# A change to a kernel

A Trainium2 kernel in raw Bass. Each change is traced through the code before it is run; then its result is given, and at the end why.

## The inputs

From the reference program:

~~~python
D_MODEL = 2048
BATCH = 1
SEQ = 256
DEPTH = 2
RET_HEADS = 4
RET_HEAD_DIM = D_MODEL // 8
RET_V_DIM = D_MODEL // 8
RET_W = RET_HEADS * RET_HEAD_DIM
RET_VW = RET_HEADS * RET_V_DIM
RET_CHUNK = 128
ROPE_BASE = 10000.0
LRU_W = D_MODEL // 2
LRU_BLOCKS = 8
LRU_BW = LRU_W // LRU_BLOCKS
LRU_CONV = 4
LRU_C = 8.0
MOBA_HEADS = 16
MOBA_HEAD_DIM = D_MODEL // MOBA_HEADS
MOBA_W = MOBA_HEADS * MOBA_HEAD_DIM
MOBA_BLOCK = 256
MOBA_TOPK = 3
MOBA_QCHUNK = 32
REL_BUCKETS = 32
REL_MAX_DIST = 128
D_FF = 11 * D_MODEL // 4
FFN_CONV = 3
EPS = 1e-6
EV_IN = 3 * RET_W + RET_VW + 2 * LRU_W
EV_CAT = RET_VW + LRU_W
OD_IN = 3 * MOBA_W
kernel_name = "hybrid_retention_rglru_moba_convffn"
_drawn_inputs = setup_inputs
def setup_inputs(seed: int = 0) -> dict:
    key = jax.random.key(seed)
    ks = jax.random.split(key, 24)
    ne = (DEPTH + 1) // 2
    no = DEPTH // 2
    f32 = jnp.float32
    def nrm(k, shape, fan):
        return jax.random.normal(k, shape, f32) * (fan ** -0.5)
    def gain(k, shape):
        return 1.0 + 0.02 * jax.random.normal(k, shape, f32)
    def small(k, shape):
        return 0.01 * jax.random.normal(k, shape, f32)
    u = jax.random.uniform(ks[11], (ne, LRU_W), f32, minval=0.9, maxval=0.999)
    p = u ** (1.0 / LRU_C)
    lam = jnp.log(p) - jnp.log1p(-p)
    return {
        "x": jax.random.normal(ks[0], (BATCH, SEQ, D_MODEL), f32),
        "norm_mix": gain(ks[1], (DEPTH, D_MODEL)),
        "norm_ffn": gain(ks[2], (DEPTH, D_MODEL)),
        "ev_w_in": nrm(ks[3], (ne, D_MODEL, EV_IN), D_MODEL),
        "ret_norm": gain(ks[4], (ne, RET_VW)),
        "lru_conv_w": nrm(ks[5], (ne, LRU_CONV, LRU_W), LRU_CONV),
        "lru_conv_b": small(ks[6], (ne, LRU_W)),
        "lru_w_a": nrm(ks[7], (ne, LRU_BLOCKS, LRU_BW, LRU_BW), LRU_BW),
        "lru_b_a": small(ks[8], (ne, LRU_W)),
        "lru_w_i": nrm(ks[9], (ne, LRU_BLOCKS, LRU_BW, LRU_BW), LRU_BW),
        "lru_b_i": small(ks[10], (ne, LRU_W)),
        "lru_lambda": lam,
        "ev_w_out": nrm(ks[12], (ne, EV_CAT, D_MODEL), EV_CAT),
        "od_w_in": nrm(ks[13], (no, D_MODEL, OD_IN), D_MODEL),
        "q_norm": gain(ks[14], (no, MOBA_HEAD_DIM)),
        "k_norm": gain(ks[15], (no, MOBA_HEAD_DIM)),
        "od_w_out": nrm(ks[16], (no, MOBA_W, D_MODEL), MOBA_W),
        "rel_bias": 0.1 * jax.random.normal(ks[17], (REL_BUCKETS, MOBA_HEADS), f32),
        "ffn_w_up": nrm(ks[18], (DEPTH, D_MODEL, 2 * D_FF), D_MODEL),
        "ffn_conv_w": nrm(ks[19], (DEPTH, FFN_CONV, 2 * D_FF), FFN_CONV),
        "ffn_conv_b": small(ks[20], (DEPTH, 2 * D_FF)),
        "ffn_w_down": nrm(ks[21], (DEPTH, D_FF, D_MODEL), D_FF),
    }
def setup_inputs(seed=0):
    import zlib
    import numpy as np
    out = dict(_drawn_inputs(seed))
    spreads = {}
    factors = {'norm_ffn': 2.71,
     'ret_norm': 6.013,
     'lru_conv_b': 2.689,
     'lru_b_a': 64.0,
     'lru_b_i': 54.247,
     'q_norm': 8.0,
     'k_norm': 8.0,
     'rel_bias': 26.333,
     'ffn_conv_b': 5.542}
    for name, (base, spread) in spreads.items():
        noise = np.random.default_rng([zlib.crc32(name.encode()), seed]).standard_normal(out[name].shape)
        drawn = base * np.exp(spread * noise) if base else spread * noise
        out[name] = __import__('jax').numpy.asarray(drawn.astype(out[name].dtype))
    for name, factor in factors.items():
        out[name] = (out[name] * factor).astype(out[name].dtype)
    return out
~~~

## The kernel

This version passes the check below. Parts that the changes do not touch are left out, as marked.

~~~python
import numpy as np
import concourse.bass as bass
from concourse import mybir
F32, F32R = mybir.dt.float32, mybir.dt.float32r
ALU, ACT, AX = mybir.AluOpType, mybir.ActivationFunctionType, mybir.AxisListType
P = 128
D = 2048
S = 256
KT = D // P
D_FF = 11 * D // 4
FT = D_FF // P
NB = 512
BT = NB // P
CT = 2
RING = 4
KC = KT // CT
# ... lines 17 to 22 left out
HEADS, HEAD_DIM = 16, 128
REL_BUCKETS, REL_MAX_DIST = 32, 128
# ... lines 25 to 32 left out
    PARAM_AT[_name] = N_PARAMS
    N_PARAMS += _n
EVEN_BLOCKS = [("xl", 0, 4096), ("xl", 1, 4608), ("gl", 0, 5120), ("gl", 1, 5632),
               ("q", 0, 0), ("k", 0, 1024), ("v", 0, 2048), ("g", 0, 3072),
# ... lines 37 to 42 stand in the diff
    def __init__(self, layer):
        self.layer = layer
        self.n_in = layer * LAYER_BLOCKS
        self.n_out = self.n_in + INB
        self.n_up = self.n_out + OUTB
        self.n_down = self.n_up + 2 * PAIRS
        self.q_in = layer * LAYER_TURNS
# ... lines 50 to 53 left out
        self.cross_in = layer * (10 + OUTB + 2 * PAIRS + OUTB)
# ... lines 55 to 57 left out
        self.normed_in = layer * (10 + 2 * PAIRS)
# ... lines 59 to 61 left out
        self.eng, self.sem, self.base, self.n = eng, sem, 0, 0
# ... lines 63 to 69 left out
def build(nc, x_t, params, w_gates, rope, decay, rel_bias, buckets, identity,
# ... lines 71 to 73 left out
    phases = (Phase(0), Phase(1))
# ... lines 75 to 82 left out
    w_hi, _ = place("w_hi", [P, RING, CT, NB], F32R)
    w_lo, _ = place("w_lo", [P, RING, CT, NB], F32R)
    x_res, _ = place("x_res", [P, KT, S])
    xs, _ = place("xs", [P, KT, 2, S], F32R)
# ... lines 87 to 92 left out
    rstd, _ = place("rstd", [P, S + 2])
# ... lines 94 to 97 left out
    small, _ = place("small", [P, 4, 8])
# ... lines 99 to 116 left out
    rv, rv_at = work("rv", [P, 2, NB])
# ... lines 118 to 127 left out
    av, _ = work("av", [P, 2, 2, NB])
# ... lines 129 to 131 left out
    rel_ext, _ = place("rel_ext", [P, HEADS], F32, act_at)
    bucket_t, _ = place("bucket_t", [P, 3 * P], F32, act_at + 64)
    line, _ = place("line", [P, 3 * P], F32, act_at + 64 + 3 * P * 4)
    bias_line = nc.dram_tensor("bias_line", (HEADS, 3 * P), F32, kind="Internal").ap()
    ps = nc.alloc_psum_tensor("ps", [P, 8, NB], F32)
    def sem(name):
        return nc.alloc_semaphore(name)
    landed = [sem(f"landed{s}") for s in range(RING)]
    hi_ready, lo_ready, chunk_used = sem("hi_ready"), sem("lo_ready"), sem("chunk_used")
    cross_copied, acc_drained, normed = sem("cross_copied"), sem("acc_drained"), sem("normed")
    x_loaded = [sem(f"x_loaded{j}") for j in range(4)]
    const_loaded, work_loaded = sem("const_loaded"), sem("work_loaded")
    consts_set = sem("consts_set")
# ... lines 145 to 150 left out
    lam_abs, lam_exp, lru_c_ready = sem("lam_abs"), sem("lam_exp"), sem("lru_c_ready")
    line_done, line_copied, line_stored = sem("line_done"), sem("line_copied"), sem("line_stored")
# ... lines 153 to 155 left out
    gates_done, gates_read, lru_tanh, lru_sqrt = sem("gates_done"), sem("gates_read"), sem("lru_tanh"), sem("lru_sqrt")
    mix_prod, mix_hi, mix_lo = sem("mix_prod"), sem("mix_hi"), sem("mix_lo")
    rot_ready, gate_silu = sem("rot_ready"), sem("gate_silu")
    ret_scored, ret_s_ready, ret_out = sem("ret_scored"), sem("ret_s_ready"), sem("ret_out")
    ret_squared, ret_copied, ret_summed, ret_rsq, ret_stat_read = (
        sem("ret_squared"), sem("ret_copied"), sem("ret_summed"), sem("ret_rsq"), sem("ret_stat_read"))
# ... lines 162 to 165 left out
    turned, turned_copied, pv_done = sem("turned"), sem("turned_copied"), sem("pv_done")
# ... lines 167 to 170 left out
    def tiles(bank, n=4):
# ... lines 172 to 178 left out
    def _(sp):
        def load(w, q, c, cols, rows):
            s = c % RING
            turn = q + c // RING
            if not (isinstance(turn, int) and turn == 0):
                sp.wait_ge(lo_ready, RING * (turn - 1) + s + 1)
            src = w[rows * CT * P:(rows + 1) * CT * P, cols].rearrange("(t p) n -> p t n", p=P)
            sp.dma_start(raw[:, s, :, :], src).then_inc(landed[s], 16)
        for ph in phases:
# ... lines 188 to 202 left out
    def _(pool):
        nc.gpsimd.memset(ones[:, :], 1.0).then_inc(consts_set, 1)
        pool.wait_ge(consts_set, 1)
        nc.gpsimd.memset(rel_ext[REL_BUCKETS:REL_BUCKETS + 1, :], MASKED).then_inc(consts_set, 1)
        pool.wait_ge(line_copied, 1)
        pool.dma_start(bias_line[:, :], line[0:HEADS, :]).then_inc(line_stored, 16)
        pool.wait_ge(line_stored, 16)
        pool.wait_ge(chunk_used, RING * LAYER_TURNS)
        hankel = bass.AP(bias_line.tensor, 0, [[1, P], [3 * P, HEADS], [1, S]])
        pool.dma_start(bias[:, :, :], hankel).then_inc(bias_loaded, 16)
        for b in range(OUTB):
            pool.wait_ge(acc_drained, phases[1].n_down + b + 1)
# ... lines 215 to 217 left out
    def _(eng):
        act_f = nc.scalar.activation
        step = Steps(eng, act_step)
        for j in range(4):
            eng.dma_start(x_res[:, j * BT:(j + 1) * BT, :], x_t[:, j * BT:(j + 1) * BT, :]).then_inc(x_loaded[j], 16)
            if j == 0:
                eng.dma_start(par[:, :], params).then_inc(const_loaded, 16)
        eng.dma_start(rel_ext[0:REL_BUCKETS, :], rel_bias).then_inc(work_loaded, 16)
        eng.dma_start(bucket_t[0:REL_BUCKETS + 1, :], buckets).then_inc(work_loaded, 16)
        eng.dma_start(gates_w[:, :, :, :], w_gates).then_inc(work_loaded, 16)
        eng.dma_start(rope_t[:, :, :], rope).then_inc(work_loaded, 16)
        eng.dma_start(decay_t[:, :, :], decay).then_inc(work_loaded, 16)
        eng.dma_start(ident[:, :], identity).then_inc(work_loaded, 16)
        def split(q, c):
            s, turn = c % RING, q + c // RING
            eng.wait_ge(landed[s], 16 * (turn + 1))
            if not (isinstance(turn, int) and turn == 0):
                eng.wait_ge(chunk_used, RING * (turn - 1) + s + 1)
            act_f(w_hi[:, s, :, :], raw[:, s, :, :], ACT.Copy).then_inc(hi_ready, 1)
        def copy_cross(n, used, group):
            eng.wait_ge(chunk_used, used)
            if not (isinstance(n, int) and n == 0):
                eng.wait_ge(acc_drained, n)
            act_f(cross[:, :, :], ps[:, 4 * group:4 * group + 4, S:2 * S], ACT.Copy).then_inc(cross_copied, 1)
        def split_x(j, norm):
            for t in range(j * BT, (j + 1) * BT):
                ins = act_f(xs[:, t, 0, :], x_res[:, t, :], ACT.Copy, scale=param("gain", norm * KT + t))
            ins.then_inc(xs_hi, 1)
            if j or norm:
                eng.wait_ge(ss_added, 4 * norm + j)
            act_f(buf_g[:, :, :], x_res[:, j * BT:(j + 1) * BT, :], ACT.Square).then_inc(squared, 1)
        def residual(stage, j, n, used, group, norm):
            if stage == 2:
                copy_cross(n, used, group)
            if stage == 3 and norm is not None:
                eng.wait_ge(acc_drained, n + 1)
                split_x(j, norm)
        def stats(norm):
            eng.wait_ge(stat_read, norm + 1)
            act_f(stat_y, stat_v, ACT.Abs_reciprocal_sqrt).then_inc(stat_rsq, 1)
        def mlp_post(stage, ph, half, j, last=None):
            n, k = ph.n_up + 2 * j + half, ph.layer * 2 * PAIRS + 2 * j + half
            buf = buf_v if half else buf_g
            if stage == 2:
                copy_cross(n, chunk_end(ph.q_up + 4 * j + 2 * half, KC - 1), half)
            if stage == 3:
                eng.wait_ge(normed, ph.normed_up + 2 * j + half + 1)
                for t in range(BT):
                    w = conv_at(ph.layer, FFN_TAPS - 1, half, j, t)
                    b = conv_b_at(ph.layer, half, j, t)
                    ins = act_f(buf[:, t, :], h[:, t, :], ACT.Identity, scale=w, bias=b)
                ins.then_inc(tap_first, 1)
            if stage == 6 and half == 0:
                eng.wait_ge(conv_done, k + 1)
                act_f(buf_g[:, :, :], buf_g[:, :, :], ACT.Gelu_apprx_tanh).then_inc(gelu_done, 1)
            if stage == 7 and half == 1:
                g = ph.layer * PAIRS + j
                eng.wait_ge(prod_ready, g + 1)
                act_f(act[:, bass.ds(j * BT, BT), 0, :], buf_v[:, :, :], ACT.Copy).then_inc(act_hi, 1)
# ... lines 277 to 282 left out
        def lru_conv_first(half):
            eng.wait_ge(normed, half + 1)
            for t in range(BT):
                k = half * BT + t
                ins = act_f(xc[:, k, :], h[:, t, :], ACT.Identity, scale=param("lru_conv_w", (LRU_TAPS - 1) * 8 + k),
# ... lines 288 to 302 stand in the diff
                    c = half * BT + t
                    ins = act_f(lru_t[:, t, :], buf_g[:, t, :], ACT.Tanh, scale=lru_c[:, c:c + 1])
                ins.then_inc(lru_tanh, 1)
        def lru_root(half):
            eng.wait_ge(lru_tanh, half + 1)
            act_f(buf_g[:, :, :], lru_t[:, :, :], ACT.Sqrt, scale=-1.0).then_inc(lru_sqrt, 1)
        def mix_split(k, first_tile, src):
# ... lines 310 to 312 left out
            act_f(act[:, first_tile:first_tile + BT, 0, :], src, ACT.Copy).then_inc(mix_hi, 1)
        def gelu_branch(half):
            eng.wait_ge(normed, 3 + half)
            act_f(gl_gelu[:, half * BT:(half + 1) * BT, :], h[:, :, :], ACT.Gelu_apprx_tanh).then_inc(gelu_gl, 1)
        def silu_gate(grp):
            eng.wait_ge(normed, (7, 10)[grp])
            act_f(ret_gate[:, :, :], h[:, :, :], ACT.Silu).then_inc(gate_silu, 1)
        def ret_square(grp):
            eng.wait_ge(ret_out, grp + 1)
            act_f(ret_sq[:, :, :], tiles(6), ACT.Square).then_inc(ret_squared, 1)
        def ret_rsqrt(grp):
            eng.wait_ge(ret_stat_read, grp + 1)
            act_f(buf_g[:, 0:2, :], buf_g[:, 2:4, :], ACT.Abs_reciprocal_sqrt).then_inc(ret_rsq, 1)
        def qk_square(i, is_k):
            src = ak if is_k else aq
            eng.wait_ge(normed, phases[1].normed_in + 2 * i + is_k + 1)
            act_f(att_sq[:, :, :], src[:, i % 2, :, :], ACT.Square).then_inc(qk_squared, 1)
        def qk_rsqrt(i, is_k):
            eng.wait_ge(qk_stat_read, 2 * i + is_k + 1)
            act_f(buf_g[:, :, :], buf_v[:, :, :], ACT.Abs_reciprocal_sqrt).then_inc(qk_rsq, 1)
        def exps(i):
            eng.wait_ge(negmax_ready, i + 1)
            for b in range(BT):
                for r, part in enumerate((slice(0, P), slice(P, 3 * P))):
                    k = 2 * b + r
                    ins = act_f(probs[:, b, part], probs[:, b, part], ACT.Exp, bias=small[:, 1, k:k + 1],
                                accum_out=small[:, 2, k:k + 1])
            ins.then_inc(exp_done, 1)
        def copy_turned(i):
            eng.wait_ge(turned, i + 1)
            act_f(probs_t[:, :, :], ps[:, 4:8, 0:3 * P], ACT.Copy).then_inc(turned_copied, 1)
        def att_split(i):
            eng.wait_ge(pv_done, i + 1)
            act_f(act[:, i * BT:(i + 1) * BT, 0, :], tiles(4), ACT.Copy).then_inc(mix_hi, 1)
# ... lines 347 to 353 stand in the diff
                lru_gates(stage, (2, 5).index(b))
            if b in (3, 6) and stage == 4:
                lru_root((3, 6).index(b))
            if b in (4, 7) and stage == 6:
                half = (4, 7).index(b)
                mix_split(half, 8 + half * BT, buf_v[:, :, :])
            if b in (3, 4) and stage == 3:
                gelu_branch(b - 3)
            if b in (8, 12) and stage == 3:
                silu_gate((8, 12).index(b))
            if (b, stage) in ((8, 4), (12, 1)):
# ... lines 365 to 412 stand in the diff
            for b in range(OUTB):
                for c in range(KC):
                    split(ph.q_out + 2 * b, c)
                    if b == 0:
                        post(INB, c)
                    else:
                        residual(c, b - 1, ph.n_out + b - 1, RING * (ph.q_out + 2 * b), (b - 1) % 2, 2 * l + 1)
# ... lines 420 to 443 left out
    def _(pe):
        mm = nc.tensor.matmul
        def chunk_products(q, c, src, kt, group, first, last):
            s, turn = c % RING, q + c // RING
            pe.wait_ge(lo_ready, RING * turn + s + 1)
            for u in range(CT):
                for m in range(BT):
                    bank, cols = 4 * group + m, slice(m * P, (m + 1) * P)
                    rhs = src[:, kt + u, :, :].rearrange("p a s -> p (a s)")
# ... lines 453 to 467 stand in the diff
            mm(ps[:, 4, 0:S], ones[:, :], sumsq[:, :], start=True, stop=True)
            for t in range(2):
                ins = mm(ps[:, 4, S + t:S + t + 1], sumsq[:, t * P:(t + 1) * P], ones[:, 0:1], start=True, stop=True)
# ... lines 471 to 478 stand in the diff
                             start=True, stop=True)
# ... lines 480 to 487 stand in the diff
                    for e in range(2):
                        ins = mm(ps[:, 4 + a, to], rk[:, 2 * a + e, keys], rq[:, 2 * a + e, queries],
                                 start=e == 0, stop=e == 1)
            ins.then_inc(ret_scored, 1)
        def weighted_values(out, values, cols, weights):
            mm(out, values[:, 0, cols], weights[:, 0:S], start=True, stop=False, skip_group_check=True)
            return mm(out[:, P:S], values[:, 1, cols], weights[:, S:S + P], start=False, stop=True, skip_group_check=True)
        def ret_values(grp):
            pe.wait_ge(ret_s_ready, grp + 1)
            pe.wait_ge(acc_drained, (6, 10)[grp] + 1)
            for a in range(2):
                for e in range(2):
                    cols = slice((2 * a + e) * P, (2 * a + e + 1) * P)
                    ins = weighted_values(tiles(6)[:, 2 * a + e, :], rv, cols, ret_s[:, a, :])
            ins.then_inc(ret_out, 1)
        def ret_sums(grp):
            pe.wait_ge(ret_squared, grp + 1)
            for a in range(2):
                for e in range(2):
# ... lines 507 to 528 stand in the diff
                ins = mm(ps[:, 4 + b, P:3 * P], q[:, P:S], k[:, 0:S], start=True, stop=True)
            ins.then_inc(scored, 1)
        def turn(i):
            pe.wait_ge(probs_ready, i + 1)
            for b in range(BT):
                for r in range(3):
                    part = slice(r * P, (r + 1) * P)
                    ins = nc.tensor.transpose(ps[:, 4 + b, part], probs[:, b, part], ident[:, :])
            ins.then_inc(turned, 1)
        def att_values(i):
            pe.wait_ge(turned_copied, i + 1)
            pe.wait_ge(acc_drained, phases[1].n_in + 3 * i + 3)
            for b in range(BT):
                cols = slice(b * P, (b + 1) * P)
                ins = weighted_values(tiles(4)[:, b, :], av[:, i % 2], cols, probs_t[:, b, :])
# ... lines 544 to 570 stand in the diff
                    if b == 0 and c % 2 == 0:
                        pe.wait_ge(xs_lo, 4 * (2 * l) + c // 2 + 1)
# ... lines 573 to 588 stand in the diff
                        extra(INB, c)
                    if c == 0:
                        pe.wait_ge(acc_drained, ph.n_out + b if b == 0 else ph.n_out + b - 1)
                    kt = CT * MIX_ORDER[l][c]
                    if b == 0 and c % 2 == 0:
                        pe.wait_ge(mix_lo, 4 * l + c // 2 + 1)
                    if b == 1 and c == 0:
                        if l == 0:
                            pe.wait_ge(ret_stat_read, 2)
                    chunk_products(ph.q_out + 2 * b, c, act, kt, b % 2, c == 0, c == KC - 1)
            for half in range(2):
                for c in range(KC):
                    if half == 0 and c % 2 == 0:
                        pe.wait_ge(xs_lo, 4 * (2 * l + 1) + c // 2 + 1)
                    if c == 0:
                        pe.wait_ge(acc_drained, ph.n_up + half - 1)
                    if half == 0 and c == 6:
                        pe.wait_ge(acc_drained, ph.n_up)
# ... lines 607 to 610 left out
            with pe.Fori(1, PAIRS) as j:
                for half in range(2):
                    pe.wait_ge(acc_drained, ph.n_up + 2 * j + half - 1)
                    for c in range(KC):
                        chunk_products(ph.q_up + 4 * j + 2 * half, c, xs, CT * c, half, c == 0, c == KC - 1)
            for b in range(OUTB):
                pe.wait_ge(acc_drained, ph.n_down + b - 1)
# ... lines 618 to 622 left out
    def _(eng):
        v = nc.vector
        stt, tt, ts = v.scalar_tensor_tensor, v.tensor_tensor, v.tensor_scalar
        step = Steps(eng, dve_step)
        def split(q, c):
            s, turn = c % RING, q + c // RING
            eng.wait_ge(hi_ready, RING * turn + s + 1)
            tt(w_lo[:, s, :, :], raw[:, s, :, :], w_hi[:, s, :, :].bitcast(F32), ALU.subtract).then_inc(lo_ready, 1)
        def drain_normed(n, n_cross, n_normed, group, dst):
            eng.wait_ge(cross_copied, n_cross)
            step.sync()
            tt(dst, ps[:, 4 * group:4 * group + 4, 0:S], cross[:, :, :], ALU.add).then_inc(acc_drained, 1)
# ... lines 635 to 645 stand in the diff
            x = x_res[:, j * BT:(j + 1) * BT, :]
            step.sync()
            step(tt(x, x, cross[:, :, :], ALU.add))
            step.sync()
            tt(x, x, ps[:, 4 * group:4 * group + 4, 0:S], ALU.add).then_inc(acc_drained, 1)
            eng.wait_ge(acc_drained, n + 1)
        def split_x(j, norm):
            eng.wait_ge(xs_hi, 4 * norm + j + 1)
            for t in range(j * BT, (j + 1) * BT):
                ins = stt(out=xs[:, t, 1, :], in0=x_res[:, t, :], scalar=param("gain", norm * KT + t),
                          in1=xs[:, t, 0, :].bitcast(F32), op0=ALU.mult, op1=ALU.subtract)
            ins.then_inc(xs_lo, 1)
        def sum_squares(j, norm):
            eng.wait_ge(squared, 4 * norm + j + 1)
            if j == 0 and norm:
                eng.wait_ge(rstd_ready, norm)
            step.sync()
            dst = sumsq[:, :] if j == 0 else stat_sum
            v.tensor_reduce(dst, buf_g[:, :, :].rearrange("p t s -> p s t"), AX.X, ALU.add).then_inc(ss_added, 1)
            eng.wait_ge(ss_added, 4 * norm + j + 1)
            if j:
                ins = tt(sumsq[:, :], sumsq[:, :], stat_sum, ALU.add)
                if j == 3:
                    ins.then_inc(ss_ready, 1)
                    eng.wait_ge(ss_ready, norm + 1)
                else:
                    step(ins)
# ... lines 673 to 685 left out
        def stats(norm):
            eng.wait_ge(stat_summed, norm + 1)
            step.sync()
            ts(stat_v, ps[:, 4, 0:S + 2], 1.0 / D, EPS, ALU.mult, ALU.add).then_inc(stat_read, 1)
# ... lines 690 to 692 left out
            stt(out=rstd[:, :], in0=rstd[:, :], scalar=1.5, in1=stat_y, op0=ALU.add, op1=ALU.mult).then_inc(rstd_ready, 1)
            eng.wait_ge(rstd_ready, norm + 1)
        def mlp_post(stage, ph, half, j):
            n, k = ph.n_up + 2 * j + half, ph.layer * 2 * PAIRS + 2 * j + half
            buf = buf_v if half else buf_g
            if stage == 2:
                drain_normed(n, ph.cross_up + 2 * j + half + 1, ph.normed_up + 2 * j + half + 1, half, h[:, :, :])
# ... lines 700 to 713 left out
            if half and stage >= 6:
                g = ph.layer * PAIRS + j
                if stage == 6:
                    eng.wait_ge(gelu_done, g + 1)
                    tt(buf_v[:, :, :], buf_v[:, :, :], buf_g[:, :, :], ALU.mult).then_inc(prod_ready, 1)
# ... lines 719 to 728 left out
        def lru_constant():
            lam = par[:, PARAM_AT["lru_lambda"]:PARAM_AT["lru_lambda"] + 8]
            a, y, s, z = (small[:, k, :] for k in range(4))
            step(ts(z, lam, -1.0, None, ALU.mult))
            step.sync()
            tt(a, lam, z, ALU.max).then_inc(lam_abs, 1)
            eng.wait_ge(lam_exp, 1)
            step(ts(s, y, 2.0, None, ALU.add))
            step.sync()
            step(v.reciprocal(a, s))
            step.sync()
            step(tt(s, a, y, ALU.mult))
            step.sync()
            step(tt(y, s, s, ALU.mult))
            step.sync()
            step(ts(a, y, 2.0 / (2 * LOG1P_TERMS - 1), 2.0 / (2 * LOG1P_TERMS - 3), ALU.mult, ALU.add))
            for k in range(LOG1P_TERMS - 3, -1, -1):
                step.sync()
                step(tt(a, a, y, ALU.mult))
                step.sync()
                step(ts(a, a, 2.0 / (2 * k + 1), None, ALU.add))
            step.sync()
            step(tt(a, a, s, ALU.mult))
            step(ts(z, z, 0.0, None, ALU.max))
            step.sync()
            step(tt(a, a, z, ALU.add))
            step.sync()
            ts(lru_c[:, :], a, -4.0, None, ALU.mult).then_inc(lru_c_ready, 1)
# ... lines 757 to 784 left out
        def lru_scan(stage, half):
            if stage == 3:
                step.sync()
                step(stt(out=buf_g[:, :, :], in0=buf_g[:, :, :], scalar=2.0, in1=lru_w[:, :, :], op0=ALU.mult, op1=ALU.mult))
                eng.wait_ge(gates_read, half + 1)
# ... lines 790 to 798 left out
            if stage == 6:
                eng.wait_ge(gelu_gl, half + 1)
                step.sync()
                tt(buf_v[:, :, :], buf_v[:, :, :], gl_gelu[:, half * BT:(half + 1) * BT, :], ALU.mult).then_inc(mix_prod, 1)
            if stage == 7:
                mix_split(half, 8 + half * BT, buf_v[:, :, :])
        def mix_split(k, first_tile, src):
            eng.wait_ge(mix_hi, k + 1)
            part = act[:, first_tile:first_tile + BT, :, :]
# ... lines 808 to 819 stand in the diff
                tt(d[:, :, 1, :], b[:, :, 0, :], a[:, :, 1, :], ALU.add).then_inc(rot_ready, 1)
                eng.wait_ge(rot_ready, k + 1)
        def ret_decay(grp):
            eng.wait_ge(ret_scored, grp + 1)
            step.sync()
            for a in range(2):
                d = decay_t[:, 2 * grp + a, :]
# ... lines 827 to 831 left out
        def ret_copy(grp):
            eng.wait_ge(ret_squared, grp + 1)
            step.sync()
            v.tensor_copy(ret_o[:, :, :], tiles(6)).then_inc(ret_copied, 1)
        def ret_norm(stage, grp):
            y, x, t = buf_g[:, 0:2, :], buf_g[:, 2:4, :], buf_v[:, 0:2, :]
            if stage == 0:
                eng.wait_ge(ret_summed, grp + 1)
                eng.wait_ge(ret_copied, grp + 1)
                step.sync()
                ts(x, tiles(4, 2), 1.0 / RET_DIM, EPS, ALU.mult, ALU.add).then_inc(ret_stat_read, 1)
                eng.wait_ge(ret_stat_read, grp + 1)
            elif stage == 1:
# ... lines 845 to 850 stand in the diff
                             in1=y[:, k // 2, :], op0=ALU.mult, op1=ALU.mult))
                eng.wait_ge(gate_silu, grp + 1)
                step.sync()
                tt(ret_o[:, :, :], ret_o[:, :, :], ret_gate[:, :, :], ALU.mult).then_inc(mix_prod, 1)
            else:
                mix_split(2 + grp, grp * BT, ret_o[:, :, :])
        def even_post(b, stage):
            ph = phases[0]
# ... lines 859 to 876 stand in the diff
                ret_decay((7, 11).index(b))
            if (b, stage) in ((8, 4), (12, 1)):
                ret_copy((8, 12).index(b))
            if (b, stage) in ((8, 7), (12, 4)):
# ... lines 881 to 888 stand in the diff
                return
            if last == "xl":
                eng.wait_ge(xc_first, (2, 3).index(b) + 1)
            if last == "gl":
                eng.wait_ge(gelu_gl, (4, 5).index(b) + 1)
            if last == "g":
                eng.wait_ge(gate_silu, 1)
        def qk_norm(part, i, is_k):
            k = 2 * i + is_k
            y, x, t = buf_g[:, :, :], buf_v[:, :, :], att_sq[:, :, :]
            dst = (ak if is_k else aq)[:, i % 2, :, :]
            if part == 0:
                eng.wait_ge(qk_summed, k + 1)
                step.sync()
                ts(x, tiles(6), 1.0 / HEAD_DIM if is_k else 1.0, EPS if is_k else EPS * HEAD_DIM,
                   ALU.mult, ALU.add).then_inc(qk_stat_read, 1)
                eng.wait_ge(qk_stat_read, k + 1)
            if part == 1:
                eng.wait_ge(qk_rsq, k + 1)
                newton(y, x, t)
            if part == 2:
                step.sync()
                step(stt(out=y, in0=t, scalar=1.5, in1=y, op0=ALU.add, op1=ALU.mult))
                step.sync()
                stt(out=dst, in0=dst, scalar=param("k_norm" if is_k else "q_norm"), in1=y,
                    op0=ALU.mult, op1=ALU.mult).then_inc(qk_ready, 1)
                eng.wait_ge(qk_ready, k + 1)
        def logits(i):
# ... lines 917 to 928 left out
            ts(small[:, 1, :], small[:, 0, :], -1.0, None, ALU.mult).then_inc(negmax_ready, 1)
        def normalise(i):
# ... lines 931 to 933 left out
            for b in range(BT):
                for r, part in enumerate((slice(0, P), slice(P, 3 * P))):
                    k = 2 * b + r
                    ins = ts(probs[:, b, part], probs[:, b, part], small[:, 3, k:k + 1], None, ALU.mult)
# ... lines 938 to 940 left out
            eng.wait_ge(probs_ready, i + 1)
        def odd_post(b, stage):
            ph = phases[1]
# ... lines 944 to 982 stand in the diff
                    if b == 0 and c == 7:
                        stats(2 * l)
            for b in range(OUTB):
                for c in range(KC):
# ... lines 987 to 1020 left out
    half = RET_DIM // 2
# ... lines 1022 to 1034 left out
    return rope, decay.transpose(1, 0, 2).astype(np.float32), buckets, np.eye(P, dtype=np.float32)
# ... lines 1036 to 1062 left out
~~~

## The check

Each version is built for the chip and then run in the instruction-level simulator with its race detector on. The run must end, and the outputs must be finite and agree with the reference within bounds. A version can fail by a data race, a semaphore race, a deadlock, NaN or inf, wrong values, a read of memory that it has not written, or a refusal by the build. The simulator fills memory that was never written with NaN and refuses most reads of bytes that still belong to an earlier tile. The race detector takes semaphore waits and drains, with what follows from them, as order. Queue order serves between TensorE's matmuls and transposes, except in the row-tile case below; on another engine it does not order a compute instruction's write after an earlier compute instruction's read, whatever the distance. It also counts as data races, when nothing orders them, two engines on one PSUM bank and 32-partition quadrant, reads included; two matmuls from different row tiles of one tiling mode into one bank and quadrant; and two Pool instructions in which different Q7 cores both read or both write the same 16 partitions, the cores being counted from each operand's start partition. A wait on an engine's compute instruction covers its earlier compute instructions. Most reads of SBUF or PSUM bytes last written under another tensor's name are refused, padding included.

## Change 1, to the kernel above

~~~diff
--- before.py
+++ after.py
@@ -37,6 +37,8 @@
                ("q", 1, 512), ("k", 1, 1536), ("v", 1, 2560), ("g", 1, 3584)]
 ODD_BLOCKS = [(kind, i, at * D + i * NB) for i in range(4) for at, kind in enumerate("qkv")]
 INB = len(EVEN_BLOCKS)
+EVEN_GROUPS = [0, 1, 0, 1, 0, 0, 1, 0, 0, 1, 0, 0]
+ODD_GROUPS = [0, 0, 1, 0, 0, 1, 0, 0, 1, 0, 0, 0]
 LAYER_BLOCKS = INB + OUTB + 2 * PAIRS + OUTB
 LAYER_TURNS = (INB * KC + OUTB * KC + 2 * PAIRS * KC + OUTB * FC) // RING
 class Phase:
@@ -288,15 +290,15 @@
                             bias=param("lru_conv_b", k))
             ins.then_inc(xc_first, 1)
         def lru_gates(stage, half):
-            if stage == 3:
+            if stage == 4:
                 eng.wait_ge(gates_done, half + 1)
                 for t in range(BT):
                     step(act_f(buf_g[:, t, :], tiles(4)[:, t, :], ACT.Sigmoid, bias=param("lru_b_a", half * BT + t)))
-            if stage == 4:
+            if stage == 5:
                 for t in range(BT):
                     ins = act_f(buf_v[:, t, :], tiles(6)[:, t, :], ACT.Sigmoid, bias=param("lru_b_i", half * BT + t))
                 ins.then_inc(gates_read, 1)
-            if stage == 5:
+            if stage == 6:
                 step.sync()
                 eng.wait_ge(lru_c_ready, 1)
                 for t in range(BT):
@@ -347,7 +349,7 @@
         def even_post(b, stage):
             ph = phases[0]
             if stage == 2 and b and EVEN_BLOCKS[b - 1][0] != "v":
-                copy_cross(b - 1, RING * (ph.q_in + 2 * b), 0)
+                copy_cross(b - 1, RING * (ph.q_in + 2 * b), EVEN_GROUPS[b - 1])
             if b in (1, 2) and stage == 3:
                 lru_conv_first(b - 1)
             if b in (2, 5):
@@ -365,48 +367,45 @@
                 ret_square((8, 12).index(b))
             if (b, stage) in ((8, 7), (12, 4)):
                 ret_rsqrt((8, 12).index(b))
-            if (b, stage) in ((9, 1), (12, 5)):
+            if (b, stage) in ((9, 2), (12, 5)):
                 grp = (9, 12).index(b)
                 mix_split(2 + grp, grp * BT, ret_o[:, :, :])
         def odd_post(b, stage):
             ph = phases[1]
             if stage == 2 and b and ODD_BLOCKS[b - 1][0] != "v":
-                copy_cross(ph.n_in + b - 1, RING * (ph.q_in + 2 * b), 0)
+                copy_cross(ph.n_in + b - 1, RING * (ph.q_in + 2 * b), ODD_GROUPS[b - 1])
             i, kind = b // 3, b % 3
+            if b in (4, 7, 10) and stage == 3:
+                copy_turned(i - 1)
             if kind in (1, 2):
                 if stage == 3:
                     qk_square(i, kind - 1)
-                if stage == 7:
+                if stage == 5:
                     qk_rsqrt(i, kind - 1)
-            tail = b == 12
-            if kind == 0 and i:
-                if stage == 3:
-                    exps(i - 1)
-                if tail and stage == 4:
-                    copy_turned(3)
-                if tail and stage == 5:
-                    att_split(3)
-            if kind == 1 and i and stage == 1:
-                copy_turned(i - 1)
-            if kind == 2 and i and stage == 0:
-                att_split(i - 1)
+            if (b, stage) in ((3, 5), (6, 5), (9, 5), (12, 2)):
+                exps(i - 1)
+            if (b, stage) == (12, 3):
+                copy_turned(3)
+            if (b, stage) in ((4, 7), (7, 7), (11, 4), (12, 4)):
+                att_split((4, 7, 11, 12).index(b))
         eng.wait_ge(const_loaded, 16)
-        for j in range(4):
-            eng.wait_ge(x_loaded[j], 16)
-            split_x(j, 0)
-        eng.wait_ge(lam_abs, 1)
-        act_f(small[:, 1, :], small[:, 0, :], ACT.Exp, scale=-1.0).then_inc(lam_exp, 1)
-        eng.wait_ge(line_done, 1)
-        act_f(line[0:HEADS, :], ps[0:HEADS, 5, 0:3 * P], ACT.Copy).then_inc(line_copied, 1)
-        eng.wait_ge(consts_set, 2)
         for ph in phases:
             l = ph.layer
             post = odd_post if l else even_post
             for b in range(INB):
                 for c in range(KC):
+                    if (l, b, c % 2) == (0, 0, 0):
+                        eng.wait_ge(x_loaded[c // 2], 16)
+                        split_x(c // 2, 0)
                     split(ph.q_in + 2 * b, c)
                     if b == 0 and l:
                         residual(c, 3, phases[0].n_down + 3, RING * ph.q_in, 1, 2)
+                    if (l, b, c) == (0, 0, 5):
+                        eng.wait_ge(line_done, 1)
+                        act_f(line[0:HEADS, :], ps[0:HEADS, 5, 0:3 * P], ACT.Copy).then_inc(line_copied, 1)
+                    if (l, b, c) == (0, 1, 7):
+                        eng.wait_ge(lam_abs, 1)
+                        act_f(small[:, 1, :], small[:, 0, :], ACT.Exp, scale=-1.0).then_inc(lam_exp, 1)
                     post(b, c)
                     if b == 0 and c == 7:
                         stats(2 * l)
@@ -453,15 +452,16 @@
                     mm(ps[:, bank, :], w_hi[:, s, u, cols], rhs, start=first and u == 0, stop=False)
                     ins = mm(ps[:, bank, 0:S], w_lo[:, s, u, cols], rhs[:, 0:S], start=False, stop=last and u == CT - 1)
             ins.then_inc(chunk_used, 1)
-        def chunk_values(q, c, first, last):
+        def chunk_values(q, c, group, first, last):
             s, turn = c % RING, q + c // RING
             pe.wait_ge(lo_ready, RING * turn + s + 1)
             for u in range(CT):
                 for t in range(2):
                     x_hi, x_lo = (xs[:, CT * (c % KC) + u, a, t * P:(t + 1) * P] for a in range(2))
-                    mm(ps[:, t, :], x_hi, w_hi[:, s, u, :], start=first and u == 0, stop=False)
-                    mm(ps[:, t, :], x_hi, w_lo[:, s, u, :], start=False, stop=False)
-                    ins = mm(ps[:, t, :], x_lo, w_hi[:, s, u, :], start=False, stop=last and u == CT - 1)
+                    out = ps[:, 4 * group + t, :]
+                    mm(out, x_hi, w_hi[:, s, u, :], start=first and u == 0, stop=False)
+                    mm(out, x_hi, w_lo[:, s, u, :], start=False, stop=False)
+                    ins = mm(out, x_lo, w_hi[:, s, u, :], start=False, stop=last and u == CT - 1)
             ins.then_inc(chunk_used, 1)
         def stats(norm):
             pe.wait_ge(ss_ready, norm + 1)
@@ -471,8 +471,7 @@
             ins.then_inc(stat_summed, 1)
         def lru_gate_products(half):
             pe.wait_ge(xc_ready, half + 1)
-            if half:
-                pe.wait_ge(gates_read, half)
+            pe.wait_ge(acc_drained, (2, 4)[half])
             for g in range(2):
                 for t in range(BT):
                     ins = mm(tiles(4 + 2 * g)[:, t, :], gates_w[:, g, half * BT + t, :], xc[:, half * BT + t, :],
@@ -480,8 +479,7 @@
             ins.then_inc(gates_done, 1)
         def ret_scores(grp):
             pe.wait_ge(rot_ready, 2 * grp + 2)
-            if grp == 0:
-                pe.wait_ge(gates_read, 2)
+            pe.wait_ge(acc_drained, (7, 10)[grp])
             for a in range(2):
                 for keys, queries, to in ((slice(0, P), slice(0, S), slice(0, S)),
                                           (slice(P, S), slice(P, S), slice(S, S + P))):
@@ -507,22 +505,31 @@
                     ins = mm(ps[:, 4, a * S:(a + 1) * S], ones[:, :], ret_sq[:, 2 * a + e, :], start=e == 0, stop=e == 1)
             ins.then_inc(ret_summed, 1)
         def even_extra(b, c):
-            if b in (2, 5) and c == 0:
+            if (b, c) in ((2, 3), (5, 0)):
                 lru_gate_products((2, 5).index(b))
-            if b in (7, 11) and c == 0:
+            if (b, c) in ((3, 0), (6, 0)):
+                pe.wait_ge(gates_read, b // 3)
+            if (b, c) in ((7, 3), (11, 0)):
                 ret_scores((7, 11).index(b))
+            if (b, c) == (9, 0):
+                pe.wait_ge(ret_copied, 1)
+                pe.wait_ge(ret_stat_read, 1)
             if b in (8, 12) and c == 0:
                 ret_values((8, 12).index(b))
             if (b, c) in ((8, 6), (12, 3)):
                 ret_sums((8, 12).index(b))
         def qk_sums(i, is_k):
             pe.wait_ge(qk_squared, 2 * i + is_k + 1)
+            if i:
+                pe.wait_ge(turned_copied, i)
             flat = att_sq[:, :, :].rearrange("p t s -> p (t s)")
             for u in range(2):
                 ins = mm(ps[:, 6 + u, :], ones[:, :], flat[:, u * NB:(u + 1) * NB], start=True, stop=True)
             ins.then_inc(qk_summed, 1)
         def scores(i):
             pe.wait_ge(qk_ready, 2 * i + 2)
+            if i < 3:
+                pe.wait_ge(acc_drained, phases[1].n_in + 3 * i + 3)
             for b in range(BT):
                 q, k = aq[:, i % 2, b, :], ak[:, i % 2, b, :]
                 mm(ps[:, 4 + b, 0:P], q[:, 0:P], k[:, 0:P], start=True, stop=True)
@@ -544,27 +551,25 @@
             ins.then_inc(pv_done, 1)
         def odd_extra(b, c):
             i, kind = b // 3, b % 3
-            tail = b == 12
-            if kind in (1, 2) and c == 6:
+            if kind in (1, 2) and c == 3:
                 qk_sums(i, kind - 1)
-            if kind == 0 and i and c == 3:
+            if (b, c) in ((3, 3), (6, 3), (9, 3), (12, 0)):
                 scores(i - 1)
-            if tail and c == 4:
-                turn(3)
-            if tail and c == 5:
-                att_values(3)
-            if kind == 1 and i and c == 0:
-                turn(i - 1)
-            if kind == 2 and i and c == 0:
-                att_values(i - 1)
-        pe.wait_ge(consts_set, 2)
-        pe.wait_ge(work_loaded, 16 * 6)
-        mm(ps[0:HEADS, 5, 0:3 * P], rel_ext[0:REL_BUCKETS + 1, :], bucket_t[0:REL_BUCKETS + 1, :],
-           start=True, stop=True).then_inc(line_done, 1)
+            if (b, c) in ((4, 0), (7, 0), (10, 0), (12, 3)):
+                turn((4, 7, 10, 12).index(b))
+            if (b, c) in ((4, 6), (7, 6), (11, 0), (12, 4)):
+                att_values((4, 7, 11, 12).index(b))
+            if (b, c) in ((5, 0), (8, 0)):
+                pe.wait_ge(mix_lo, 4 + i)
+        def bias_line_product():
+            pe.wait_ge(consts_set, 2)
+            pe.wait_ge(work_loaded, 16 * 6)
+            mm(ps[0:HEADS, 5, 0:3 * P], rel_ext[0:REL_BUCKETS + 1, :], bucket_t[0:REL_BUCKETS + 1, :],
+               start=True, stop=True).then_inc(line_done, 1)
         for ph in phases:
             l = ph.layer
             extra = odd_extra if l else even_extra
-            blocks = ODD_BLOCKS if l else EVEN_BLOCKS
+            blocks, groups = (ODD_BLOCKS, ODD_GROUPS) if l else (EVEN_BLOCKS, EVEN_GROUPS)
             for b in range(INB):
                 for c in range(KC):
                     extra(b, c)
@@ -573,16 +578,18 @@
                     if b == 0 and c == 6:
                         pe.wait_ge(xs_lo, 4 * (2 * l) + 4)
                         stats(2 * l)
-                    if c == 0 and b:
-                        pe.wait_ge(acc_drained, ph.n_in + b)
-                    if c == 0 and b == 0 and l:
-                        pe.wait_ge(acc_drained, ph.n_in - 1)
+                    if (l, b, c) == (0, 0, 5):
+                        bias_line_product()
+                    group = groups[b]
+                    if c == 0 and (b or l):
+                        same = [k for k in range(b) if groups[k] == group]
+                        pe.wait_ge(acc_drained, ph.n_in + (same[-1] + 1 if same else group - 1) if same or l else 1)
                     if b == 1 and c == 0:
                         pe.wait_ge(rstd_ready, 2 * l + 1)
                     if blocks[b][0] == "v":
-                        chunk_values(ph.q_in + 2 * b, c, c == 0, c == KC - 1)
+                        chunk_values(ph.q_in + 2 * b, c, group, c == 0, c == KC - 1)
                     else:
-                        chunk_products(ph.q_in + 2 * b, c, xs, CT * c, 0, c == 0, c == KC - 1)
+                        chunk_products(ph.q_in + 2 * b, c, xs, CT * c, group, c == 0, c == KC - 1)
             for b in range(OUTB):
                 for c in range(KC):
                     if b == 0:
@@ -635,11 +642,11 @@
             eng.wait_ge(acc_drained, n + 1)
             tt(dst, dst, spread(rstd[:, 0:S], BT), ALU.mult).then_inc(normed, 1)
             eng.wait_ge(normed, n_normed)
-        def drain_values(n, used, dst):
+        def drain_values(n, used, group, dst):
             eng.wait_ge(chunk_used, used)
             step.sync()
-            step(ts(dst[:, 0, :], ps[:, 0, :], rstd[:, S:S + 1], None, ALU.mult))
-            ts(dst[:, 1, :], ps[:, 1, :], rstd[:, S + 1:S + 2], None, ALU.mult).then_inc(acc_drained, 1)
+            step(ts(dst[:, 0, :], ps[:, 4 * group, :], rstd[:, S:S + 1], None, ALU.mult))
+            ts(dst[:, 1, :], ps[:, 4 * group + 1, :], rstd[:, S + 1:S + 2], None, ALU.mult).then_inc(acc_drained, 1)
             eng.wait_ge(acc_drained, n + 1)
         def add_residual(j, n, n_cross, group):
             eng.wait_ge(cross_copied, n_cross)
@@ -808,12 +815,12 @@
             tt(part[:, :, 1, :], src, part[:, :, 0, :].bitcast(F32), ALU.subtract).then_inc(mix_lo, 1)
             eng.wait_ge(mix_lo, k + 1)
         def rotate(stage, k, dst):
-            if stage == 3:
+            if stage == 5:
                 if k == 0:
                     eng.wait_ge(work_loaded, 16 * 6)
                 step(tt(rot_a[:, :, :], h[:, :, :], spread(rope_t[:, 0, :], BT), ALU.mult))
                 step(tt(rot_b[:, :, :], h[:, :, :], spread(rope_t[:, 1, :], BT), ALU.mult))
-            if stage == 5:
+            if stage == 7:
                 a, b, d = (m[:, :, :].rearrange("p (h u) s -> p h u s", u=2) for m in (rot_a, rot_b, dst))
                 step.sync()
                 step(tt(d[:, :, 0, :], a[:, :, 0, :], b[:, :, 1, :], ALU.subtract))
@@ -845,6 +852,7 @@
                 eng.wait_ge(ret_rsq, grp + 1)
                 newton(y, x, t)
                 step(stt(out=y, in0=t, scalar=1.5, in1=y, op0=ALU.add, op1=ALU.mult))
+            elif stage == 2:
                 step.sync()
                 for k in range(BT):
                     step(stt(out=ret_o[:, k, :], in0=ret_o[:, k, :], scalar=param("ret_norm", grp * BT + k),
@@ -859,18 +867,18 @@
             if stage == 2 and b:
                 kind = EVEN_BLOCKS[b - 1][0]
                 if kind == "v":
-                    drain_values(b - 1, RING * (ph.q_in + 2 * b), rv)
+                    drain_values(b - 1, RING * (ph.q_in + 2 * b), EVEN_GROUPS[b - 1], rv)
                 else:
                     values_before = sum(x[0] == "v" for x in EVEN_BLOCKS[:b])
                     h_free(b)
-                    drain_normed(b - 1, b - values_before, b - values_before, 0, h[:, :, :])
+                    drain_normed(b - 1, b - values_before, b - values_before, EVEN_GROUPS[b - 1], h[:, :, :])
             if b in (1, 2) and stage in (4, 5, 6):
                 lru_conv(stage, b - 1)
             if b in (3, 6):
                 lru_decay(stage, (3, 6).index(b)) if stage >= 4 else None
             if b in (4, 7):
                 lru_scan(stage, (4, 7).index(b))
-            if b in (5, 6, 9, 10) and stage in (3, 5):
+            if b in (5, 6, 9, 10) and stage in (5, 7):
                 k = (5, 6, 9, 10).index(b)
                 rotate(stage, k, rk if k % 2 else rq)
             if (b, stage) in ((7, 7), (11, 5)):
@@ -881,8 +889,10 @@
                 ret_norm(0, (8, 12).index(b))
             if (b, stage) in ((9, 0), (12, 4)):
                 ret_norm(1, (9, 12).index(b))
-            if (b, stage) in ((9, 1), (12, 5)):
+            if (b, stage) in ((9, 1), (12, 4)):
                 ret_norm(2, (9, 12).index(b))
+            if (b, stage) in ((9, 3), (12, 5)):
+                ret_norm(3, (9, 12).index(b))
         def h_free(b):
             last = EVEN_BLOCKS[b - 2][0] if b >= 2 else None
             if b == 1:
@@ -944,39 +954,36 @@
             if stage == 2 and b:
                 kind, i, _ = ODD_BLOCKS[b - 1]
                 if kind == "v":
-                    drain_values(ph.n_in + b - 1, RING * (ph.q_in + 2 * b), av[:, i % 2])
+                    drain_values(ph.n_in + b - 1, RING * (ph.q_in + 2 * b), ODD_GROUPS[b - 1], av[:, i % 2])
                 else:
                     k = 2 * i + (kind == "k") + 1
-                    drain_normed(ph.n_in + b - 1, ph.cross_in + k, ph.normed_in + k, 0,
+                    drain_normed(ph.n_in + b - 1, ph.cross_in + k, ph.normed_in + k, ODD_GROUPS[b - 1],
                                  (ak if kind == "k" else aq)[:, i % 2, :, :])
             i, kind = b // 3, b % 3
-            tail = b == 12
-            if kind in (1, 2) and stage == 7:
-                qk_norm(0, i, kind - 1)
-            if kind == 2 and stage < 2:
-                qk_norm(1 + stage, i, 0)
-            if kind == 0 and i and stage < 2:
-                qk_norm(1 + stage, i - 1, 1)
-            if kind == 0 and i and stage == 3:
+            if kind in (1, 2) and stage in (4, 6, 7):
+                qk_norm((4, 6, 7).index(stage), i, kind - 1)
+            if (b, stage) in ((3, 4), (6, 4), (9, 4), (12, 2)):
                 logits(i - 1)
-            if kind == 0 and i and stage == (3 if tail else 5):
+            if (b, stage) in ((3, 6), (6, 6), (9, 6), (12, 3)):
                 normalise(i - 1)
-            if (kind == 2 and i and stage == 1) or (tail and stage == 5):
-                k = i - 1
+            if (b, stage) in ((4, 7), (7, 7), (11, 7), (12, 5)):
+                k = (4, 7, 11, 12).index(b)
                 eng.wait_ge(mix_hi, 4 + k + 1)
                 part = act[:, k * BT:(k + 1) * BT, :, :]
                 tt(part[:, :, 1, :], tiles(4), part[:, :, 0, :].bitcast(F32), ALU.subtract).then_inc(mix_lo, 1)
         eng.wait_ge(const_loaded, 16)
-        for j in range(4):
-            split_x(j, 0)
-            sum_squares(j, 0)
-        lru_constant()
         for ph in phases:
             l = ph.layer
             post = odd_post if l else even_post
             for b in range(INB):
                 for c in range(KC):
+                    if (l, b, c % 2) == (0, 0, 0):
+                        split_x(c // 2, 0)
                     split(ph.q_in + 2 * b, c)
+                    if (l, b, c % 2) == (0, 0, 0):
+                        sum_squares(c // 2, 0)
+                    if (l, b, c) == (0, 1, 7):
+                        lru_constant()
                     if b == 0 and l:
                         residual(c, 3, phases[0].n_down + 3, ph.cross_in, 1, 2)
                     post(b, c)
~~~

### Trace

1. Hunks in order.
 - `EVEN_GROUPS`, `ODD_GROUPS`: PSUM half (banks 0-3 or 4-7) per input block.
 - ACT `lru_gates`: stages 3,4,5 become 4,5,6; `copy_cross` takes the group.
 - ACT posts: `mix_split` for retention at (9,2); `copy_turned`, `qk_rsqrt`, `exps`, `att_split` are rescheduled. The start-up splits, `line` copy and lambda Exp move inside block loops; ACT's `consts_set` wait goes.
 - PE `chunk_values`: banks `4 * group + t`.
 - PE gate products and `ret_scores`: `gates_read` waits become `acc_drained` waits. New waits come at (3,0), (6,0), (9,0), in `qk_sums` and in `scores`.
 - PE `odd_extra` is rescheduled; `bias_line_product` moves to (0,5); block waits follow the group.
 - DVE: `drain_values` takes a group; rotate goes to stages 5,7; `ret_norm` is split in four; the odd schedule, start-up splits and `lru_constant` move.

2. Pacing. With g = 8b+c, ACT's split(g) waits for `chunk_used` g-3. Chunk g-4 needed DVE's split(g-4), so ACT post(g) follows DVE posts through g-5. PE extra(g) follows chunk g-1, hence DVE split(g-1) and DVE posts only through g-2. A PE wait before chunk g can be met by a post as late as g+3. A DVE or ACT post(g) may wait on PE extra up to g+1.

3. Does start-up deadlock? At c=0 ACT gives `xs_hi`, `squared`, `hi_ready`; DVE runs split_x, split, sum_squares. ACT's split_x(1) at c=2 wants `ss_added` 1, given at DVE c=0. PE's stats at (0,6) wants `ss_ready` 1, given at DVE c=6. ACT at (0,5) wants `line_done`, issued by PE before chunk 5. PE waited on `consts_set` 2 and the six loads there, so ACT inherits the removed wait through `line_done`. The bank 5 copy precedes block 1, which waits for `acc_drained` 1, itself behind `cross_copied`. `lru_constant` and the Exp meet at (1,7): `lam_abs`, then `lam_exp`, both after their splits. `lru_c_ready` is first wanted by ACT at (2,6). No cycle.

4. Even block waits. Block 1: `same` is empty and l is 0, so it waits for 1, given at DVE (1,2), g=10 against PE g=8, within three. Block 5 follows block 4 in group 0 and waits for 5, given at (5,2), g=42 against 40. Block 8 waits for 8, given at (8,2). These close.

5. Gates. Half 0 at (2,3) waits for `acc_drained` 2, block 1's drain at (2,2). ACT reads banks 4-5 at (2,4) and 6-7 at (2,5), then gives `gates_read` 1; block 3 waits for it at (3,0). Half 1 at (5,0) waits for 4, block 3's drain; block 6 waits for `gates_read` 2. `buf_v` rewritten by ACT at (5,5), g=45, follows DVE posts through 40, including the mix split at 39. Closed.

6. Retention. v0 sits in banks 4-5; `ret_scores(0)` at (7,3) waits for 7, the drain at (7,2). `ret_decay` reads at (7,7); `ret_values(0)` waits for `ret_s_ready` 1 and uses banks 6-7. Sums reuse bank 4 afterwards. Block 9 waits for `ret_copied` 1 and `ret_stat_read` 1, covering both bank pairs. Group 1 scores wait for `acc_drained` 10, block 9's drain. `rot_ready` 4 comes at DVE (10,7), just before PE (11,0).

7. Did the later rotate expose `h`? The reads at (5,5) go through `step`, and the next `drain_normed` calls `step.sync()` before writing. The rotate at stage 7 ends with a wait on `rot_ready`. The work-buffer placement of `rot_a` and `rot_b` is left out, so aliasing cannot be judged.

8. `ret_norm`: parts 0, 1 and 2 run at (12,4) with `step.sync()` between the newton result and its use; `gate_silu` 2 comes at ACT (12,3). ACT's `mix_split` at (12,5) follows `mix_prod`, and DVE's follows `mix_hi`. `mix_lo` 4 is wanted by PE at (12,6). Closed.

9. Odd, i=0. Block 0 waits for n_in-1, leaving only the group 1 down block undrained. `qk_sums(0,0)` at (1,3) uses banks 6-7; DVE reads them at (1,4), ACT takes the root at (1,5), and DVE continues at (1,6) and (1,7). v0 (block 2) uses banks 4-5. `scores(0)` at (3,3) waits for `qk_ready` 2 and `acc_drained` n_in+3, so all four banks are free.

10. Odd, the repeating trip. `turn(0)` at (4,0) waits for `probs_ready` 1. ACT's (4,3) does `copy_turned` before `qk_square`, and `qk_sums(1,0)` waits for `turned_copied` 1. `att_values(0)` at (4,6) writes `tiles(4)`, banks 4-5. ACT reads at (4,7); DVE reads at (4,7) and gives `mix_lo` 5. Block 5 reuses banks 4-5 after `pe.wait_ge(mix_lo, 4 + i)` with i=1, so 5. Trip i=2 waits for 6 at (8,0). Both close.

11. Odd, the last trip. `att_values(2)` is at (11,0) and writes banks 4-5. ACT's `att_split` index 2 runs at (11,4); DVE's is `(11, 7)`. Block 11 (v3) is in group 0, so no block wait guards banks 4-5 here. The next writer is `scores(3)` at (12,0), writing `ps[:, 4 + b, ...]`, banks 4 to 7. Which wait covers the DVE read of `tiles(4)`?

12. `scores(3)` executes `pe.wait_ge(qk_ready, 2 * i + 2)`, value 8, and `if i < 3` skips the other wait. On DVE at b=11, stage 7, kind is 2, so `odd_post` first runs `qk_norm(2, 3, 1)`, whose last `stt` does `.then_inc(qk_ready, 1)`, reaching 8. Only afterwards does the same post run `eng.wait_ge(mix_hi, 4 + k + 1)` (7) and `tt(part[:, :, 1, :], tiles(4), ...)` giving `mix_lo` 7. Thus the increment that releases PE precedes the read it would need to cover.

13. Could another PE wait cover it? Chunk (11,7) waited for `lo_ready` from DVE's split(11,7), which comes before this post. In the out loop, `extra(INB, c)` stands before both `pe.wait_ge(acc_drained, ...)` and the `mix_lo` wait, so neither helps; at c=0 that `mix_lo` wait is only 5 in any case. The ACT read at (11,4) is safe: `qk_rsq` from (11,5) precedes `qk_norm(1)` and so `qk_ready`. The DVE read is unordered with PE's write.

14. The conflict is on banks 4 and 5, all quadrants, and also on the same bytes: `tiles(4)` spans both banks and `scores(3)` writes columns 0 to 383 of each. The Trainium skill's PSUM page says a TensorE write and a VectorE read on one bank and quadrant collide and that the hardware does not arbitrate.

15. Remaining places: `turn(3)` at (12,3) follows `probs_ready` 4 from DVE (12,3), and `att_values(3)` at (12,4) wants `turned_copied` 4 and `acc_drained` n_in+12, both reachable.

16. Ranking: no deadlock was found on the printed lines. The missing order between DVE's read for head group 2 and `scores(3)` exists on every schedule, since no semaphore links them. Wrong values could follow from the overwrite, but the detector would meet the race first. The forecast is a PSUM data race near the end of layer 1's input blocks.

Verdict before the run: it fails with a data race (chance of passing: 4 in 100).

### Result

The version failed with a data race.

~~~text
PsumBankConflict: PSUM bank conflict (core 0): DVE READ(ps) and the earlier PE WRITE(ps) both use PSUM bank 4, partitions 0-31, and nothing orders them: the earlier instruction is PE instruction #7784 and engine DVE is only synchronized with PE instructions through #7734.
Prior Instruction I-9641 :  PE Matmult out=[dt.float32@ps_set+2176:[[4096, 128], [1, 256]]] in=[dt.float32@ak_82_set+1024:[[2048, 128], [1, 256]], dt.float32@aq_81_set+1152:[[2048, 128], [1, 128]]] start_tensor_calc=True stop_tensor_calc=True tile_size=(128, 128) tile_position=(0, 0) 
Current Instruction I-14098 : DVE TensorTensor wait:S[mix_hi]>=7 out=[dt.float32r@act_54_set+4352:[[22528, 128], [512, 4], [1, 256]]] in=[dt.float32@ps_set+2048:[[4096, 128], [1, 1024]], dt.float32@act_54_set+4096:[[22528, 128], [512, 4], [1, 256]]] op=AluOpType.subtract  update:S[mix_lo]++1
~~~

## Trying a fix

Steps 11 to 13 found this. I-9641 is a matmul of `scores(3)` writing bank 4; I-14098, with `mix_hi` >= 7, is DVE's (11,7) residual subtraction. PE must wait for its `mix_lo`: four from layer 0 plus three makes 7, or `4 + i`.

~~~diff
--- before.py
+++ after.py
@@ -531,4 +531,6 @@
             if i < 3:
                 pe.wait_ge(acc_drained, phases[1].n_in + 3 * i + 3)
+            else:
+                pe.wait_ge(mix_lo, 4 + i)
             for b in range(BT):
                 q, k = aq[:, i % 2, b, :], ak[:, i % 2, b, :]
~~~

The new wait for `mix_lo` 7 puts the (11,7) read of banks 4 and 5 before `scores(3)`. It adds no cycle: the same DVE post already gives the awaited `qk_ready` 8, and its `mix_hi` 7 needs only `att_values(2)`, issued at (11,0). The eighth `mix_lo` follows `pv_done` 4, hence this wait. No buffer or count grows. The remaining risk is a second fault in the rescheduled work buffers, whose placement is partly left out. Chance of passing: 84 in 100.

The patched version passed the check.

The pass confirms that the race is gone and shows no second fault in the simulator; the patched version was not run on a chip. The patch cures the fault with no more order than this reuse needs. It gives up only the overlap of `scores(3)` with DVE's subtraction. Another place to mend is DVE's `odd_post` at (11,7): with the read before `qk_norm`, `qk_ready` 8 would cover it, though no run tested that.

## Why change 1 failed

The deciding rule, that two engines on one PSUM bank and quadrant need an order, stands in the check and on the Trainium skill's PSUM page. Before the change, DVE read at (11,1), ahead of the key norm at (12,1) that gives `qk_ready` 8, so that wait covered the read. By that page a chip can raise `PSUM_COLLISION`, and DVE could read overwritten bytes (not run).

The trace in hindsight. The forecast before the first run was right, and steps 11 to 13 decided it. Recounted: the `qk_ready` wait is 2·3+2 = 8, the uncovered `mix_lo` is 4+2+1 = 7, and the output wait at c=0 is 4+0+1 = 5. Step 7 left the aliasing of `rot_a` and `rot_b` open because the placement lines are left out. The patched version keeps the rotate schedule, and its pass settles that doubt, as well as the deadlock questions of steps 3, 4 and 15, for the simulator only.

To carry over. When products are rescheduled onto shared PSUM banks, check for each bank reuse, the last trip included, that the writer is ordered after every other engine's read of the bank, directly or through a chain of waits. An increment that the reading engine gives just before its read does not give that order.
